# A change to a kernel

A Trainium2 kernel in raw Bass. Each change is traced through the code before it is run; then its result is given, and at the end why.

## The inputs

From the reference program:

~~~python
D_MODEL = 1024
BATCH = 1
SEQ = 256
DEPTH = 1
CHUNK = 64
Q_BLOCK = 128
POOL_WINDOWS = (2, 4, 8, 16)
N_POOL_GROUPS = len(POOL_WINDOWS)
POOL_WIDTH = D_MODEL // 2
POOL_GROUP = POOL_WIDTH // N_POOL_GROUPS
N_HEADS = 4
HEAD_DIM = D_MODEL // 16
V_HEAD_DIM = 2 * HEAD_DIM
QK_WIDTH = N_HEADS * 2 * HEAD_DIM
ATTN_WIDTH = N_HEADS * V_HEAD_DIM
ROT_DIM = HEAD_DIM // 4
ROPE_THETA = 500000.0
N_BRANCHES = 2
IN_WIDTH = POOL_WIDTH + 2 * QK_WIDTH + ATTN_WIDTH + N_BRANCHES * D_MODEL
N_EXPERTS = 32
TOP_K = 4
D_EXPERT = D_MODEL
SWIGLU_LIMIT = 7.0
SWIGLU_ALPHA = 1.702
NORM_EPS = 1e-6
kernel_name = "hybrid_pool_diffattn_moe_block"
_drawn_inputs = setup_inputs
def setup_inputs(seed: int = 0) -> dict:
    key = jax.random.key(seed)
    ks = jax.random.split(key, 26)
    f32 = jnp.float32
    nrm = lambda k, shape, sc: jax.random.normal(k, shape, f32) * sc
    L, D, E, F = DEPTH, D_MODEL, N_EXPERTS, D_EXPERT
    return {
        "x": nrm(ks[0], (BATCH, SEQ, D), 1.0),
        "mix_norm_g": 1.0 + nrm(ks[1], (L, D), 0.05),
        "w_in": nrm(ks[2], (L, D, IN_WIDTH), D ** -0.5),
        "b_branch_gate": nrm(ks[3], (L, N_BRANCHES * D), 0.02),
        "pool_w": nrm(ks[4], (L, N_POOL_GROUPS, POOL_GROUP, POOL_GROUP), POOL_GROUP ** -0.5),
        "pool_scale": 1.0 + nrm(ks[5], (L, POOL_WIDTH), 0.1),
        "pool_up": nrm(ks[6], (L, POOL_WIDTH, D), POOL_WIDTH ** -0.5),
        "q_norm_g": 1.0 + nrm(ks[7], (L, HEAD_DIM), 0.05),
        "k_norm_g": 1.0 + nrm(ks[8], (L, HEAD_DIM), 0.05),
        "lambda_q1": nrm(ks[9], (L, HEAD_DIM), 0.1),
        "lambda_k1": nrm(ks[10], (L, HEAD_DIM), 0.1),
        "lambda_q2": nrm(ks[11], (L, HEAD_DIM), 0.1),
        "lambda_k2": nrm(ks[12], (L, HEAD_DIM), 0.1),
        "subln_g": 1.0 + nrm(ks[13], (L, V_HEAD_DIM), 0.05),
        "attn_up": nrm(ks[14], (L, ATTN_WIDTH, D), ATTN_WIDTH ** -0.5),
        "w_out": nrm(ks[15], (L, D, D), D ** -0.5),
        "ffn_norm_g": 1.0 + nrm(ks[16], (L, D), 0.05),
        "router_w": nrm(ks[17], (L, D, E), D ** -0.5),
        "router_b": nrm(ks[18], (L, E), 0.01),
        "exp_w_gate": nrm(ks[19], (L, E, D, F), D ** -0.5),
        "exp_b_gate": nrm(ks[20], (L, E, F), 0.02),
        "exp_w_up": nrm(ks[21], (L, E, D, F), D ** -0.5),
        "exp_b_up": nrm(ks[22], (L, E, F), 0.02),
        "exp_w_down": nrm(ks[23], (L, E, F, D), F ** -0.5),
        "exp_b_down": nrm(ks[24], (L, E, D), 0.02),
    }
def setup_inputs(seed=0):
    import zlib
    import numpy as np
    out = dict(_drawn_inputs(seed))
    spreads = {}
    factors = {'b_branch_gate': 3.16,
     'lambda_k1': 5.419,
     'exp_b_gate': 7.054,
     'exp_b_up': 8.0,
     'exp_b_down': 6.691}
    for name, (base, spread) in spreads.items():
        noise = np.random.default_rng([zlib.crc32(name.encode()), seed]).standard_normal(out[name].shape)
        drawn = base * np.exp(spread * noise) if base else spread * noise
        out[name] = __import__('jax').numpy.asarray(drawn.astype(out[name].dtype))
    for name, factor in factors.items():
        out[name] = (out[name] * factor).astype(out[name].dtype)
    return out
~~~

## The kernel

This version passes the check below. Parts that the changes do not touch are left out, as marked.

~~~python
from contextlib import ExitStack
import numpy as np
import concourse.bass as bass
from concourse import mybir
ALU = mybir.AluOpType
ACT = mybir.ActivationFunctionType
AX = mybir.AxisListType
F32 = mybir.dt.float32
F32R = mybir.dt.float32r
BF16 = mybir.dt.bfloat16
I32 = mybir.dt.int32
P = 128
D = 1024
S = 256
NT = S // P
NC = D // P
# ... lines 17 to 23 left out
E = 32
# ... lines 25 to 31 left out
HALF = 512
# ... lines 33 to 37 left out
UNROLL = 5
STEPS = E // UNROLL - 1
PIECES_PER_EXPERT = 6
MATRICES = 3
HOLDS = 5
HOLD = 2 * PIECE
# ... lines 44 to 61 left out
def build(nc, A, consts, out):
    with ExitStack() as ctx:
        def sb(name, shape, dt=F32):
            return ctx.enter_context(nc.sbuf_tensor(name, shape, dt))
        def sem(name):
            return ctx.enter_context(nc.semaphore(name))
# ... lines 68 to 82 left out
        def part(n):
            at = taken[0]
# ... lines 85 to 87 left out
        def rounded(at, n):
            return arena_r[:, at:at + n]
        places = {}
        hold_front = part(HOLD)
# ... lines 92 to 113 left out
        places["hT"] = taken[0]
        hT = part(NC * S).rearrange("p (c s) -> p c s", c=NC)
        places["q"] = taken[0]
        qT = part(HEADS * S).rearrange("p (h s) -> p h s", h=HEADS)
        places["k"] = taken[0]
        kT = part(HEADS * S).rearrange("p (h s) -> p h s", h=HEADS)
        places["gate"] = taken[0]
        gate = part(2 * NC * S).rearrange("p (c s) -> p c s", c=2 * NC)
        places["x"] = taken[0]
        xt = part(NT * D).rearrange("p (t d) -> p t d", t=NT)
# ... lines 124 to 126 left out
        four_rows = part(E)
        part_logit = part(S)
        of_expert = part(2 * E).rearrange("p (h e) -> p h e", h=2)
        def pair(hi, lo, chunks):
# ... lines 131 to 137 stand in the diff
        late_place = gate[:, NC:, :].rearrange("p c s -> p (c s)")
        junk = gate[:, NC:, :].rearrange("p (t c) s -> p t (c s)", t=NT)
        taken[0] = places["hT"]
        part(3 * HALF)
        bias_rows = rounded(places["hT"], 3 * HALF).rearrange("p (k n) -> p k n", k=3)
        bias_cols = arena[:, places["x"]:places["x"] + 2 * F].rearrange("q (k p h c) -> q h k p c", k=2, h=2, c=4)
        bias_raw = arena[:, places["x"]:places["x"] + 2 * F].rearrange("q (k n) -> q k n", k=2)
# ... lines 145 to 148 left out
        assert taken[0] == places["q"]
        x2T = part(NC * S).rearrange("p (c s) -> p c s", c=NC)
        taken[0] = places["q"]
# ... lines 152 to 154 left out
        places["expert"] = taken[0]
        part(P)
        next_e = rounded(places["expert"], P).rearrange("p (h s) -> p h s", h=2)
# ... lines 158 to 196 left out
        hgate = small[:, 168:184]
# ... lines 198 to 218 left out
        matrix_in = [sem(f"matrix_in{k}") for k in range(HOLDS)]
        lower_in = [sem(f"lower_in{k}") for k in range(HOLDS)]
        up31_in = [sem(f"up31_in{i}") for i in range(3)]
        down31_in = [sem(f"down31_in{i}") for i in range(5)]
        clamp_first = sem("clamp_first")
        act_first = sem("act_first")
# ... lines 225 to 231 stand in the diff
        x_again = sem("x_again")
        con_in = sem("con_in")
        rows_in = sem("rows_in")
        mix_in = sem("mix_in")
# ... lines 236 to 281 left out
        merged = sem("merged")
        m_hi = sem("m_hi")
        m_lo = sem("m_lo")
        wo_done = sem("wo_done")
# ... lines 286 to 311 left out
        comb_ready = sem("comb_ready")
        comb_T = sem("comb_T")
        weights_ready = sem("weights_ready")
# ... lines 315 to 320 stand in the diff
        pick_ready = sem("pick_ready")
        first_pick = sem("first_pick")
        gathered = sem("gathered")
# ... lines 324 to 357 left out
        def wo_count(t, half, part=0):
            return WO_ORDER.index((t, half, part)) + 1
        def wo_columns(t, half, part):
            return (HALF + QUARTER * part, QUARTER) if (t, half) == (1, 1) else (HALF * half, HALF)
        def wo_sum(t, half, part=0):
            bank = 4 if part else 4 + 2 * t + half
            return ps[:, bank, 0:wo_columns(t, half, part)[1]]
# ... lines 365 to 379 left out
        def split_slot(n, wide=False):
            return tuple(as_chunks(ap, wide) for ap in split_piece(n))
        def by_columns(ap):
            return ap.rearrange("p (q c n) -> p c q n", q=2, c=NC)
        def hold(k):
            if k == 0:
                return hold_front.rearrange("p (h x) -> p h x", h=2)
            return ring[:, 2 * (k - 1):2 * k, :]
        def hold_chunks(k):
            return hold(k).rearrange("p h (c n) -> p h c n", c=4)
        def landings(k):
            return len([n for n in range(k, MATRICES * E, HOLDS) if n not in TAIL])
        PASS = MATRICES * UNROLL
        PAIR = MATRICES * (E - 2)
        FINE = E - 5
        GATE30, UP30, GATE31, DOWN30, UP31, DOWN31 = range(PAIR, PAIR + 6)
# ... lines 396 to 402 stand in the diff
            if n < PAIR:
                return divmod(n, MATRICES)
            return ((E - 2, 0), (E - 2, 1), (E - 1, 0), (E - 2, 2), (E - 1, 1), (E - 1, 2))[n - PAIR]
        h_split = tuple(ring_r[seat[H_SLOT]][:, NC * S * i:NC * S * (i + 1)].rearrange("p (c s) -> p c s", c=NC)
# ... lines 407 to 414 left out
        strips = ([("qkv", i) for i in range(6)] + [("u", g) for g in range(NG)]
                  + [("gate", c) for c in range(NC - 1)] + [("group", i) for i in range(2)] + [("gate", NC - 1)]
                  + [("pup", c) for c in range(NC)] + [("gate", NC + c) for c in range(NC)]
                  + [("aup", c) for c in range(NC)])
        strip_no = {s: n for n, s in enumerate(strips)}
        def strip_bank(s):
            return ps[:, strip_no[s] % 2, :]
        def strip_wait(eng, s):
            eng.wait_ge(strip_done, strip_no[s] + 1)
        def strip_release(ins, s):
            ins.then_inc(strip_free[strip_no[s] % 2], 1)
        def strip_read(eng, s):
            eng.wait_ge(strip_free[strip_no[s] % 2], strip_no[s] // 2 + 1)
        def front_piece_free(eng, n):
            last = {Q_P: ("qkv", 1), K_P: ("qkv", 3), V_P: ("qkv", 5), U_P: ("u", 3), GA_P: ("gate", 3),
                    GA_P + 1: ("gate", 7), PUP_P: ("pup", NC - 1), GB_P: ("gate", 11), GB_P + 1: ("gate", 15),
# ... lines 431 to 433 left out
            else:
                eng.wait_ge(wo_done, wo_count(1, n - WO_P, n - WO_P))
        @block.sync
        def _(sp):
            def weights_of(n):
                return A[("exp_w_gate", "exp_w_up", "exp_w_down")[matrix(n)[1]]][0]
            def flat_rows(n, expert=None):
                src = weights_of(n).rearrange("e (p r) n -> p e (r n)", p=P)
                return src[:, bass.ds(matrix(n)[0] if expert is None else expert, 1), :].rearrange("p e x -> p (e x)")
            def by_halves(n, expert=None):
# ... lines 444 to 456 stand in the diff
                expert = base + in_pass
                if not halves:
                    sp.dma_start(hold(k).rearrange("p h x -> p (h x)"), flat_rows(n, expert)).then_inc(matrix_in[k], 16)
                    return
                src = by_halves(n, expert)
                if n in TAIL:
                    for signal, c0, c1 in zip(TAIL_IN[n], TAIL[n], TAIL[n][1:]):
                        if c0 == 4:
                            sp.wait_ge(piece_done, of_round + both_halves)
                        half, first = divmod(c0, 4)
                        columns = slice(D * first, D * (first + c1 - c0))
                        sp.dma_start(hold(k)[:, half, columns], src[:, half, columns]).then_inc(signal, 16)
                    return
                sp.dma_start(hold(k)[:, 0, :], src[:, 0, :]).then_inc(matrix_in[k], 16)
                sp.wait_ge(piece_done, of_round + both_halves)
                sp.dma_start(hold(k)[:, 1, :], src[:, 1, :]).then_inc(lower_in[k], 16)
            def load_first_holds():
                for n in range(1, HOLDS - 1):
# ... lines 475 to 500 stand in the diff
                        load_matrix(r, step * UNROLL, n)
                for n in range(PASS * STEPS, MATRICES * E):
                    load_matrix(r, 0, n)
            sp.dma_start(xt[:, 0, :], A["x"][0, 0:P, :]).then_inc(x_in[0], 16)
            r0, src = rows[0]
            sp.dma_start(prow[r0:r0 + src.shape[0], :], src).then_inc(mix_in, 16)
            sp.dma_start(xt[:, 1, :], A["x"][0, P:S, :]).then_inc(x_in[1], 16)
# ... lines 508 to 510 left out
            for n, src in enumerate(front):
# ... lines 512 to 518 left out
                if n == WO1:
                    land = by_columns(ring[:, seat[n % LAND], :])
                    sp.dma_start(land[:, :, 0, :], src[:, :, 0:QUARTER]).then_inc(slot_in[n % LAND], 16)
                    sp.dma_start(land[:, :, 1, :], src[:, :, QUARTER:]).then_inc(right_cut_in, 16)
                else:
                    sp.dma_start(front_slot(n, wide=src.shape[1] == 4), src).then_inc(slot_in[n % LAND], 16)
                if n == WO_P:
                    sp.wait_ge(o_T, NT)
                    whole_gate, halves_down = flat_rows(0), by_halves(HOLDS)
                    sp.dma_start(hold_front[:, 0:6 * D], whole_gate[:, 0:6 * D]).then_inc(matrix_in[0], 16)
                    sp.dma_start(hold(0)[:, 1, 2 * D:], halves_down[:, 1, 2 * D:]).then_inc(lower_in[0], 16)
# ... lines 530 to 560 left out
        def _(pe):
            mm, tr = nc.tensor.matmul, nc.tensor.transpose
            ALL = slice(None)
# ... lines 564 to 568 left out
            def mm3(dst, a, b, start, stop):
                mm(dst, a[0], b[1], start=start, stop=False)
                mm(dst, a[1], b[0], start=False, stop=False)
                return mm(dst, a[0], b[0], start=False, stop=stop)
            def both(ops, *at):
                return tuple(ap[at] for ap in ops)
# ... lines 575 to 743 left out
            def project(t, half, part=0, within=()):
                for m in range(NC):
# ... lines 746 to 748 left out
                    if t == 0 and half == 0:
                        pe.wait_ge(m_hi, m + 1)
                        pe.wait_ge(m_lo, m + 1)
                    if half == 1:
                        if t == 0 and m % 4 == 0:
                            split_wait(WO1, m // 4 + PARTS // 2)
                        cuts = slice(0, 2) if t == 0 else part
                        columns_of = tuple(by_columns(ap)[:, m, cuts] for ap in split_piece(WO1))
                    else:
# ... lines 758 to 764 stand in the diff
                pe.wait_ge(x2_ready, wo_count(t, q))
                for c in range(4):
                    last = tr(ps[:, 2 * t + q, P * c:P * (c + 1)],
                              xt[:, t, P * (4 * q + c):P * (4 * q + c + 1)], ident)
                last.then_inc(x2_T, 1)
            def turn_quarter(part):
                pe.wait_ge(x2_ready, wo_count(1, 1, part))
# ... lines 772 to 830 left out
            def turn(bank, src):
                for c in range(4):
                    last = tr(ps[:, bank, P * c:P * (c + 1)], src[:, P * c:P * (c + 1)], ident)
                return last
            def scatter_tile(t, y, weights, signal=None, fresh=False):
                for half in range(2):
                    rows = slice(BLOCK * half, BLOCK * (half + 1))
# ... lines 838 to 843 left out
                for t in range(NT):
                    last = scatter_tile(t, y, weights, signal, fresh)
                return last
# ... lines 847 to 852 stand in the diff
                        for chunk, work in between:
                            if 4 * half + c == chunk:
                                work()
                        if n in TAIL:
# ... lines 857 to 869 stand in the diff
                            elif halved(n, rolled=not isinstance(step, int)):
                                pe.wait_ge(lower_in[at], r * (16 * lowers(at, MATRICES * E)) + step * (16 * lowers(at, PASS))
                                           + 16 * lowers(at, n + 1))
# ... lines 873 to 880 stand in the diff
                            else:
                                moved = row.rearrange("q (p h c) -> q h p c", h=2, c=4)[:, to]
                            last = mm(ps[BLOCK * to:BLOCK * (to + 1), bank, :], src[:, c, half, :], moved,
                                      start=(fresh and half == 0 and c == 0), stop=(half == 1 and c == 3),
                                      skip_group_check=True)
                        if first_pass and n < HOLDS and c == 1:
                            last.then_inc(quarter_done, 1)
                    last.then_inc(piece_done, 1)
# ... lines 889 to 935 left out
            def last_pair(r):
# ... lines 937 to 965 left out
                def last_scatter(t, q):
                    at = slice(HALF // 2 * q, HALF // 2 * (q + 1))
# ... lines 968 to 1005 left out
        def _(act):
            fn = nc.scalar.activation
            act.dma_start(con[:], consts).then_inc(con_in, 16)
            for r0, src in rows[1:]:
                act.dma_start(prow[r0:r0 + src.shape[0], :], src).then_inc(rows_in, 16)
# ... lines 1011 to 1013 left out
            for t in range(NT):
                act.wait_ge(x_in[t], 16)
                fn(junk[:, t, :], xt[:, t, :], ACT.Square, accum_out=ss[:, t:t + 1]).then_inc(x_sq, 1)
                act.wait_ge(x_var, t + 1)
                fn(rstd[:, t:t + 1], var[:, t:t + 1], ACT.Sqrt).then_inc(x_std, 1)
            def hi_part(n, q):
# ... lines 1020 to 1027 left out
                nc.scalar.copy(quarter(hi, q), quarter(ring[:, seat[n % LAND], :], q)).then_inc(w_hi, 1)
# ... lines 1029 to 1031 left out
            for t in range(NT):
                for q in range(2):
                    act.wait_ge(normed_T, 2 * t + q + 1)
                    place = (slice(None), slice(4 * q, 4 * q + 4), slice(P * t, P * (t + 1)))
                    nc.scalar.copy(h_split[0][place], h_normed[place]).then_inc(h_hi, 1)
            hi_parts(K_P)
            for i in range(4):
# ... lines 1039 to 1048 left out
                strip_release(fn(squares[:, i % 2, :], strip_bank(s), ACT.Square), s)
                act.wait_ge(qk_var, i + 1)
                fn(qrs[:, i, :], qrs[:, i, :], ACT.Sqrt).then_inc(qk_std, 1)
            hi_parts(U_P)
            for t in range(NT):
                s = ("qkv", 4 + t)
                strip_wait(act, s)
                strip_release(nc.scalar.copy(vtok[:, t, :], strip_bank(s)), s)
# ... lines 1057 to 1059 left out
            fn(lam2, lam2, ACT.Exp).then_inc(lam_exp, 1)
            for t in range(NT):
                act.wait_ge(qk_T, t + 1)
                nc.scalar.copy(qT[:, :, P * t:P * (t + 1)],
                               ps[:, 4 + t, :].rearrange("p (h s) -> p h s", h=HEADS)).then_inc(q_moved, 1)
            def u_copy(g):
                s = ("u", g)
                strip_wait(act, s)
                strip_release(nc.scalar.copy(uT[:, g, PAD:], strip_bank(s)[:, 0:S]), s)
# ... lines 1069 to 1075 stand in the diff
                    strip_wait(act, s)
                    if i == 0:
                        act.wait_ge(pooled, NG)
                    for g in range(2):
                        last = fn(y_split[0][:, 2 * i + g, :], strip_bank(s)[:, S * g:S * (g + 1)], ACT.Copy,
                                  scale=phalf[:, 2 * i + g:2 * i + g + 1])
# ... lines 1082 to 1087 left out
            def head_squares(t):
                act.wait_ge(o_done, HEADS * (t + 1))
                if t == 0:
                    nc.scalar.copy(otok[:, t, :], ps[:, 3, :])
                fn(junk[:, t, 0:HALF], ps[:, 3, :], ACT.Square).then_inc(o_ready, 1)
            for step in range(STEPS_ATT):
# ... lines 1094 to 1104 left out
                if 1 <= step <= len(units):
                    t, h = units[step - 1]
                    act.wait_ge(diff_T, step)
                    nc.scalar.copy(diffT[:, (step - 1) % 2, 0:P * (t + 1)], ps[:, 2, 0:P * (t + 1)]).then_inc(diffT_ready, 1)
# ... lines 1109 to 1115 left out
            fn(ors, ors, ACT.Sqrt).then_inc(o_std, 1)
            hi_parts(GB_P + 1)
            act.wait_ge(bias_in, 16 * 12)
            for half in range(2):
                rows_at = slice(2 * E * half, 2 * E * (half + 1))
                nc.scalar.copy(bias_rows[rows_at, 0:2, :].rearrange("q k (p c) -> q k p c", c=4),
                               bias_cols[rows_at, half]).then_inc(bias_hi, 1)
            nc.scalar.copy(bias_rows[:, 2, :], down_raw).then_inc(bias_hi, 1)
# ... lines 1124 to 1126 left out
            for t in range(NT):
                act.wait_ge(o_T, t + 1)
                fn(o_split[0][:, :, P * t:P * (t + 1)], ps[:, 2 + t, :].rearrange("p (h s) -> p h s", h=HEADS), ACT.Copy,
                   scale=subln8).then_inc(o_hi, 1)
            hi_parts(WO_P)
            for c in range(NC + 4, 2 * NC):
                gate_tanh(c)
# ... lines 1134 to 1140 stand in the diff
                if count > 1:
                    act.wait_ge(x2_sq, count - 1)
                at, width = wo_columns(t, half, part)
                fn(junk2[:, 0:width], xt[:, t, at:at + width], ACT.Square,
                   accum_out=ss2_last if part else ss2[:, t, half:half + 1]).then_inc(x2_sq, 1)
            def root2(t):
                act.wait_ge(x2_var, 2 * t + 1)
                act.wait_ge(x2_sq, wo_count(t, 1, t))
                fn(rstd[:, t:t + 1], ss2_last if t else ss2[:, 0, 1:2], ACT.Sqrt, scale=1.0 / D,
                   bias=ss_more if t else ss[:, 0:1]).then_inc(x2_std, 1)
            def move_gathered():
                nc.scalar.copy(h_got.rearrange("q (c p) -> q p c", c=4),
                               ps[:, 6, :].rearrange("q (p c) -> q p c", c=4)).then_inc(hg_ready, 1)
            fn(scrap[:, 1:2], scrap[:, 0:1], ACT.Sqrt)
# ... lines 1155 to 1159 left out
            nc.scalar.copy(x2T[:, 4:8, 0:P], ps[:, 1, :].rearrange("p (c s) -> p c s", c=4)).then_inc(x2T_odd, 1)
            act.wait_ge(part_done, 1)
            nc.scalar.copy(part_logit, ps[:, 0, 0:S]).then_inc(part_moved, 1)
# ... lines 1163 to 1167 left out
            for t in range(NT):
                fn(expo[:, t, :], logit[:, t, :], ACT.Exp, bias=negtop[:, t:t + 1]).then_inc(top_exp, 1)
# ... lines 1170 to 1172 left out
            nc.scalar.copy(pickT, ps[:, 5, 0:S]).then_inc(pickT_ready, 1)
            act.wait_ge(rounds_ready, 1)
            rounds = act.value_load(rounds_i[0:1, 0:1], min_val=1, max_val=ROUNDS)
            def expert(r, step, j):
                base = step * UNROLL
                done = r * E + base
                act.wait_ge(g_ready, done + (j + 1))
                fn(sig, g1, ACT.Sigmoid, scale=ALPHA).then_inc(sig_ready, 1)
# ... lines 1181 to 1183 left out
                nc.scalar.copy(actT.rearrange("p c h s -> p (c h s)"), ps[:, 7, :]).then_inc(actT_ready, 1)
                act.wait_ge(piece_done, done * PIECES_PER_EXPERT + (PIECES_PER_EXPERT * j + 6))
                act.wait_ge(pick_T, done + (j + 1))
                act.wait_ge(rows_added, r * (E - 2) + base + (j + 1))
                nc.scalar.copy(pickT, ps[:, 5, 0:S]).then_inc(pickT_ready, 1)
                nc.scalar.copy(y_e, ps[:, 7, :]).then_inc(y_ready, 1)
            def last_pair(r):
# ... lines 1191 to 1193 left out
                fn(sig, g1, ACT.Sigmoid, scale=ALPHA).then_inc(sig_ready, 1)
# ... lines 1195 to 1197 left out
                nc.scalar.copy(actT.rearrange("p c h s -> p (c h s)"), ps[:, 7, :]).then_inc(actT_ready, 1)
                act.wait_ge(pick_T, i + 1)
                nc.scalar.copy(pickT, ps[:, 5, 0:S]).then_inc(pickT_ready, 1)
                act.wait_ge(g_ready, i + 2)
                fn(sig, g1, ACT.Sigmoid, scale=ALPHA).then_inc(sig_ready, 1)
                act.wait_ge(piece_done, pieces + 2 * (DOWN30 + 1))
                nc.scalar.copy(y_e, ps[:, 7, :]).then_inc(y_ready, 1)
                act.wait_ge(pick_T, i + 2)
                nc.scalar.copy(last_pickT, ps[:, 6, 0:S]).then_inc(pickT_ready, 1)
                turned = last_actT.rearrange("p c h s -> p (c h s)")
                act.wait_ge(turn_first, r + 1)
                nc.scalar.copy(turned[:, 0:2 * P], ps[:, 4, 0:2 * P]).then_inc(actT_first, 1)
                act.wait_ge(act_T, i + 2)
                nc.scalar.copy(turned[:, 2 * P:], ps[:, 6, 2 * P:]).then_inc(actT_ready, 1)
                act.wait_ge(piece_done, pieces + 2 * (DOWN31 + 1))
                nc.scalar.copy(last_y[:, 0:HALF // 2], ps[:, 7, 0:HALF // 2]).then_inc(y_first, 1)
                nc.scalar.copy(last_y[:, HALF // 2:], ps[:, 7, HALF // 2:]).then_inc(y_ready, 1)
# ... lines 1215 to 1227 left out
            for t in range(NT):
                act.wait_ge(scattered, rounds * (2 * NT) + (2 * t + 1))
                nc.scalar.copy(y_out[:, t, 0:HALF], ps[:, 2 * t, :]).then_inc(act_out_ready, 1)
            act.wait_ge(act_out_ready, NT)
            act.dma_start(out[0, P:S, 0:HALF], y_out[:, 1, 0:HALF]).then_inc(out_done, 16)
        @block.gpsimd
        def _(pool):
# ... lines 1235 to 1239 left out
            gp = nc.gpsimd
            own(gp.memset(uT[:, :, 0:PAD], 0.0))
            gp.memset(mask_q[:, 0:CHUNK], 1.0).then_inc(mask_ready, 1)
            gp.memset(mask_q[:, CHUNK:], 0.0).then_inc(mask_ready, 1)
            gp.memset(mask_k[:], MASKED).then_inc(mask_ready, 1)
            pool.wait_ge(mask_ready, 3)
            gp.memset(four[:], NEVER).then_inc(four_ready, 1)
            pool.wait_ge(four_ready, 1)
            pool.wait_ge(con_in, 16)
            gp.tensor_copy(counts[:], con[:, C_TRI:C_TRI + 2 * P].rearrange("p (k n) -> p k n", k=2)).then_inc(counts_ready, 1)
            pool.wait_ge(counts_ready, 1)
            for g in range(NG):
                strip_read(pool, ("u", g))
                cur = uT[:, g, :]
                for k in range(g + 1):
                    lo, shift = (2 << k) - 1, 1 << k
                    nxt = sums[:, k % 2, :]
                    own(gp.tensor_tensor(nxt[:, lo:], cur[:, lo:], cur[:, lo - shift:S + PAD - shift], ALU.add))
                    cur = nxt
                gp.tensor_scalar(pT[:, g, 16:], cur[:, PAD + 16:], 1.0 / (2 << g), None, ALU.mult)
                own(gp.tensor_tensor(pT[:, g, 0:16], cur[:, PAD:PAD + 16], con[:, C_INV + 16 * g:C_INV + 16 * g + 16],
                                     ALU.mult))
# ... lines 1262 to 1268 stand in the diff
            pool.wait_ge(comb_ready, 1)
            pool.wait_ge(piece_done, 2)
            gp.tensor_copy(y_e, bias_rows[:, 2, :].bitcast(F32)).then_inc(y_ready, 1)
        @block.vector
        def _(dve):
# ... lines 1274 to 1286 left out
            for t in range(NT):
                dve.wait_ge(x_sq, t + 1)
                v.tensor_scalar(var[:, t:t + 1], ss[:, t:t + 1], 1.0 / D, EPS, ALU.mult, ALU.add).then_inc(x_var, 1)
# ... lines 1290 to 1332 left out
            v.tensor_reduce(lam2, lamv[:, 0:2, :], AX.X, ALU.add).then_inc(lam_sum, 1)
            for i in range(4):
# ... lines 1335 to 1339 left out
                if w == 0:
                    v.scalar_tensor_tensor(out=qrs[:, i, :], in0=qss[:, i, :], scalar=1.0 / HD,
                                           in1=qeps[:, t:t + 1].broadcast_to([P, 8]), op0=ALU.mult,
                                           op1=ALU.add).then_inc(qk_var, 1)
                else:
                    v.tensor_scalar(qrs[:, i, :], qss[:, i, :], 1.0 / HD, EPS, ALU.mult, ALU.add).then_inc(qk_var, 1)
# ... lines 1346 to 1357 left out
                v.tensor_tensor(z[:, :, 8:16], z[:, :, 8:16], ropeb[:, :, 8:16], ALU.add).then_inc(qk_ready, 1)
# ... lines 1359 to 1374 left out
            for step in range(len(units)):
# ... lines 1376 to 1384 left out
                v.scalar_tensor_tensor(out=diff[:, b, 0:keys], in0=prob[:, b, 1, 0:keys], scalar=ratio[:, step:step + 1],
                                       in1=prob[:, b, 0, 0:keys], op0=ALU.mult, op1=ALU.add).then_inc(diff_ready, 1)
# ... lines 1387 to 1390 left out
            for i in range(2):
                s = ("group", i)
                dve.wait_ge(y_hi, i + 1)
                for g in range(2):
                    k = 2 * i + g
                    last = v.scalar_tensor_tensor(out=y_split[1][:, k, :], in0=strip_bank(s)[:, S * g:S * (g + 1)],
                                                  scalar=phalf[:, k:k + 1],
                                                  in1=y_split[0][:, k, :].bitcast(F32), op0=ALU.mult, op1=ALU.subtract)
                strip_release(last, s)
            lo_part(GB_P, 1)
            own(head_sums(1))
            v.scalar_tensor_tensor(out=ors, in0=oss, scalar=1.0 / VD, in1=oeps, op0=ALU.mult, op1=ALU.add).then_inc(o_var, 1)
# ... lines 1403 to 1408 left out
                    v.tensor_tensor(z, full, wide(ors[:, HEADS * t:HEADS * (t + 1)], [P, HEADS, VD], 2),
                                    ALU.mult).then_inc(o_normed, 1)
            for m in range(NC):
# ... lines 1412 to 1419 stand in the diff
                    head_norms()
            lo_parts(GB_P + 1)
            dve.wait_ge(bias_hi, 3)
            for half in range(2):
                rows_at = slice(2 * E * half, 2 * E * (half + 1))
                rounded_rows = bias_rows[rows_at, 0:2, :].rearrange("q k (p c) -> q k p c", c=4)
                v.scalar_tensor_tensor(out=rounded_rows, in0=rounded_rows.bitcast(F32), scalar=con[rows_at, C_MINUS:C_MINUS + 1],
                                       in1=bias_cols[rows_at, half], op0=ALU.mult, op1=ALU.add).then_inc(bias_ready, 1)
            v.scalar_tensor_tensor(out=bias_rows[:, 2, :], in0=bias_rows[:, 2, :].bitcast(F32),
                                   scalar=con[:, C_MINUS:C_MINUS + 1], in1=down_raw, op0=ALU.mult,
                                   op1=ALU.add).then_inc(bias_ready, 1)
            lo_parts(AUP_P)
            for t in range(NT):
                dve.wait_ge(o_hi, t + 1)
                part_t = (slice(None), slice(None), slice(P * t, P * (t + 1)))
                v.scalar_tensor_tensor(out=o_split[1][part_t], in0=ps[:, 2 + t, :].rearrange("p (h s) -> p h s", h=HEADS),
                                       scalar=subln8, in1=o_split[0][part_t].bitcast(F32), op0=ALU.mult,
                                       op1=ALU.subtract).then_inc(o_lo, 1)
            lo_parts(WO_P)
            for m in range(NC):
# ... lines 1440 to 1449 stand in the diff
            v.tensor_tensor(of_expert, by_row[:, :, 0, :], by_row[:, :, 1, :], ALU.add)
            v.tensor_tensor(rw, rw, wide(cols[:, R_FFNG:R_FFNG + NC], [P, NC, E], 2), ALU.mult).then_inc(rw_ready, 1)
            dve.wait_ge(x_again, 16 * NT)
            def residual(t, half, part=0):
                dve.wait_ge(wo_done, wo_count(t, half, part))
                at, width = wo_columns(t, half, part)
                z = xt[:, t, at:at + width]
                v.tensor_tensor(z, z, wo_sum(t, half, part), ALU.add).then_inc(x2_ready, 1)
            def first_half(t):
                dve.wait_ge(x2_sq, wo_count(t, 0))
                v.tensor_scalar(ss[:, t:t + 1], ss2[:, t, 0:1], 1.0 / D, EPS, ALU.mult, ALU.add).then_inc(x2_var, 1)
# ... lines 1461 to 1463 left out
            def third_quarter():
                dve.wait_ge(x2_var, 2)
                dve.wait_ge(x2_sq, wo_count(1, 1, 0))
                v.scalar_tensor_tensor(out=ss_more, in0=ss2[:, 1, 1:2], scalar=1.0 / D, in1=ss[:, 1:2], op0=ALU.mult,
                                       op1=ALU.add).then_inc(x2_var, 1)
# ... lines 1469 to 1533 left out
            v.scalar_tensor_tensor(out=rounds_i[:], in0=cnt, scalar=3.0 * BLOCK, in1=cnt2[:, 1:2],
                                   op0=ALU.is_gt, op1=ALU.add).then_inc(rounds_ready, 1)
# ... lines 1536 to 1552 left out
            def expert(r, step, j):
                base = step * UNROLL
                done = r * E + base
                dve.wait_ge(piece_done, done * PIECES_PER_EXPERT + (PIECES_PER_EXPERT * j + 2))
# ... lines 1557 to 1561 left out
                dve.wait_ge(piece_done, done * PIECES_PER_EXPERT + (PIECES_PER_EXPERT * j + 4))
# ... lines 1563 to 1574 left out
            def last_pair(r):
                i = r * E + E - 2
                pieces = r * (E * PIECES_PER_EXPERT)
                dve.wait_ge(piece_done, pieces + 2 * (GATE30 + 1))
# ... lines 1579 to 1583 left out
                dve.wait_ge(piece_done, pieces + 2 * (UP30 + 1))
# ... lines 1585 to 1588 left out
                dve.wait_ge(piece_done, pieces + 2 * (GATE31 + 1))
# ... lines 1590 to 1593 left out
                dve.wait_ge(piece_done, pieces + 2 * (UP31 + 1))
# ... lines 1595 to 1625 left out
            for t in range(NT):
                dve.wait_ge(scattered, rounds * (2 * NT) + (2 * t + 2))
                v.tensor_copy(y_out[:, t, HALF:D], ps[:, 2 * t + 1, :]).then_inc(dve_out_ready, 1)
# ... lines 1629 to 1646 left out
~~~

## The check

Each version is built for the chip and then run in the instruction-level simulator with its race detector on. The run must end, and the outputs must be finite and agree with the reference within bounds. A version can fail by a data race, a semaphore race, a deadlock, NaN or inf, wrong values, a read of memory that it has not written, or a refusal by the build. The simulator fills memory that was never written with NaN and refuses most reads of bytes that still belong to an earlier tile.

## Change 1, to the kernel above

~~~diff
--- before.py
+++ after.py
@@ -131,7 +131,13 @@
             return tuple(rounded(a, chunks * S).rearrange("p (c s) -> p c s", c=chunks) for a in (hi, lo))
         o_split = pair(places["q"], places["k"], HEADS)
         y_split = pair(places["u"], places["p"], NG)
-        m_split = pair(places["gate"], places["gate"] + NC * S, NC)
+        tiles = gate.rearrange("p c s -> p (c s)").rearrange("p (b t c s) -> p b t c s", b=2, t=NT, c=NC)
+        m_split = tuple(rounded(places["gate"] + NC * S * b, NC * S).rearrange("p (t c s) -> p t c s", t=NT, c=NC)
+                        for b in range(2))
+        def tile_pair(m):
+            return tiles[:, m // NC, :, m % NC, :]
+        def both_tiles(ap):
+            return ap.rearrange("p (t s) -> p t s", t=NT)
         h_normed = gate[:, 0:NC, :]
         filler = rounded(places["gate"], P + HALF)
         early_place = gate[:, 0:NC, :].rearrange("p c s -> p (c s)")
@@ -225,7 +231,6 @@
         turn_first = sem("turn_first")
         actT_first = sem("actT_first")
         y_first = sem("y_first")
-        bias_read = sem("bias_read")
         piece_done = sem("piece_done")
         zero_col = sem("zero_col")
         x_in = [sem(f"x_in{t}") for t in range(NT)]
@@ -315,6 +320,7 @@
         quarter_done = sem("quarter_done")
         quarter_in = [[sem(f"quarter_in{k}_{h}") for h in range(2)] for k in range(HOLDS)]
         last_quarter_in = sem("last_quarter_in")
+        early_rows_in = sem("early_rows_in")
         left_seats_in = sem("left_seats_in")
         right_cut_in = sem("right_cut_in")
         rows_down = sem("rows_down")
@@ -396,7 +402,17 @@
         TAIL = {UP31: (0, 4, 6, 8), DOWN31: (0, 2, 4, 6, 7, 8)}
         TAIL_IN = {UP31: up31_in, DOWN31: down31_in}
         def halved(n, rolled=False):
-            return not rolled and (HOLDS <= n < PASS or n >= MATRICES * FINE)
+            return not rolled and (HOLDS <= n <= 2 * HOLDS or n >= MATRICES * FINE)
+        def moved_up(n, q):
+            if (n, q) == (HOLDS, 0):
+                return early_place
+            if n % HOLDS == 0 and q:
+                k, p = 0, (0, 1, 3)[q - 1]
+            elif q:
+                k, p = n % HOLDS, q - 1
+            else:
+                k, p = (n - 1) % HOLDS, 2 if n % HOLDS == 1 else 3
+            return hold(k)[:, p // 2, 2 * D * (p % 2):2 * D * (p % 2 + 1)]
         def lowers(k, end):
             return len([n for n in range(k, end, HOLDS) if halved(n) and n not in TAIL])
         def matrix(n):
@@ -444,13 +460,17 @@
                 src = weights_of(n).rearrange("e (p h c) n -> p e h c n", p=P, h=2)
                 src = src[:, bass.ds(matrix(n)[0] if expert is None else expert, 1)]
                 return src.rearrange("p e h c n -> p h (e c n)")
+            def quarter_of(n, q):
+                return flat_rows(n)[:, 2 * D * q:2 * D * (q + 1)]
             def load_matrix(r, base, n):
                 k = n % HOLDS
                 in_pass, _m = matrix(n)
                 of_round = r * (E * PIECES_PER_EXPERT) + base * PIECES_PER_EXPERT
                 halves = halved(n, rolled=not isinstance(base, int))
                 first_half, both_halves = 2 * (n - HOLDS) + 1, 2 * (n - HOLDS) + 2
-                if n >= HOLDS or not isinstance(base, int):
+                if not isinstance(base, int):
+                    sp.wait_ge(piece_done, of_round + both_halves + 1)
+                elif n >= HOLDS:
                     sp.wait_ge(piece_done, of_round + (first_half if halves else both_halves))
                 else:
                     sp.wait_ge(piece_done, r * (E * PIECES_PER_EXPERT))
@@ -475,26 +495,47 @@
                     front_piece_free(sp, LEFT_BY[n])
                     sp.dma_start(hold(n).rearrange("p h x -> p (h x)"), flat_rows(n)).then_inc(matrix_in[n], 16)
                 last_seats = by_halves(HOLDS - 1)
+                first_down = by_halves(HOLDS)
+                sp.wait_ge(wo_done, wo_count(0, 1))
+                sp.dma_start(late_place[:, 0:D], flat_rows(0)[:, 6 * D:7 * D]).then_inc(early_rows_in, 16)
+                sp.dma_start(early_place[:, 0:D], first_down[:, 0, 0:D]).then_inc(early_rows_in, 16)
                 sp.wait_ge(wo_done, wo_count(1, 1, 0))
                 sp.dma_start(hold(HOLDS - 1)[:, :, 0:2 * D], last_seats[:, :, 0:2 * D]).then_inc(left_seats_in, 16)
                 sp.wait_ge(wo_done, wo_count(1, 1, 1))
-                sp.dma_start(late_place, flat_rows(0)[:, 6 * D:]).then_inc(last_quarter_in, 16)
+                sp.dma_start(late_place[:, D:], flat_rows(0)[:, 7 * D:]).then_inc(last_quarter_in, 16)
                 sp.dma_start(hold(HOLDS - 1)[:, :, 2 * D:], last_seats[:, :, 2 * D:]).then_inc(matrix_in[HOLDS - 1], 16)
-                first_down = by_halves(HOLDS)
-                sp.dma_start(early_place, first_down[:, 0, 0:2 * D]).then_inc(quarter_in[0][0], 16)
+                sp.dma_start(early_place[:, D:], first_down[:, 0, D:2 * D]).then_inc(quarter_in[0][0], 16)
                 sp.wait_ge(quarter_done, 1)
-                sp.dma_start(hold(0)[:, 0, 0:2 * D], first_down[:, 0, 2 * D:]).then_inc(matrix_in[0], 16)
-                sp.wait_ge(quarter_done, 2)
-                sp.dma_start(hold(0)[:, 1, 0:2 * D], first_down[:, 1, 0:2 * D]).then_inc(quarter_in[0][1], 16)
+                sp.dma_start(moved_up(HOLDS, 1), quarter_of(HOLDS, 1)).then_inc(matrix_in[0], 16)
+                sp.wait_ge(piece_done, 1)
+                sp.dma_start(moved_up(HOLDS, 2), quarter_of(HOLDS, 2)).then_inc(quarter_in[0][1], 16)
                 for n in range(HOLDS + 1, 2 * HOLDS):
-                    k, src = n % HOLDS, by_halves(n)
-                    for half in range(2):
-                        sp.wait_ge(quarter_done, 2 * k + half + 1)
-                        sp.dma_start(hold(k)[:, half, 0:2 * D], src[:, half, 0:2 * D]).then_inc(quarter_in[k][half], 16)
-                        sp.wait_ge(piece_done, 2 * k + half + 1)
-                        sp.dma_start(hold(k)[:, half, 2 * D:], src[:, half, 2 * D:]).then_inc((matrix_in, lower_in)[half][k], 16)
+                    k = n % HOLDS
+                    if k == 1:
+                        sp.wait_ge(quarter_done, 2)
+                    else:
+                        sp.wait_ge(piece_done, 2 * k)
+                    sp.dma_start(moved_up(n, 0), quarter_of(n, 0)).then_inc(quarter_in[k][0], 16)
+                    sp.wait_ge(quarter_done, 2 * k + 1)
+                    sp.dma_start(moved_up(n, 1), quarter_of(n, 1)).then_inc(matrix_in[k], 16)
+                    sp.wait_ge(piece_done, 2 * k + 1)
+                    sp.dma_start(moved_up(n, 2), quarter_of(n, 2)).then_inc(quarter_in[k][1], 16)
+                    sp.wait_ge(quarter_done, 2 * k + 2)
+                    sp.dma_start(moved_up(n, 3), quarter_of(n, 3)).then_inc(lower_in[k], 16)
+                sp.wait_ge(piece_done, 2 * HOLDS)
+                sp.dma_start(moved_up(2 * HOLDS, 0), quarter_of(2 * HOLDS, 0)).then_inc(quarter_in[0][0], 16)
+                sp.wait_ge(piece_done, 2 * HOLDS + 2)
+                sp.dma_start(hold_front[:, 0:4 * D], flat_rows(2 * HOLDS)[:, 2 * D:6 * D]).then_inc(matrix_in[0], 16)
+                sp.dma_start(moved_up(2 * HOLDS, 3), quarter_of(2 * HOLDS, 3)).then_inc(lower_in[0], 16)
+                for n in range(2 * HOLDS + 1, PASS):
+                    k = n % HOLDS
+                    sp.wait_ge(piece_done, 2 * (n - HOLDS) + 1)
+                    sp.dma_start(moved_up(n, 0), quarter_of(n, 0)).then_inc(quarter_in[k][0], 16)
+                    sp.wait_ge(piece_done, 2 * (n - HOLDS) + 2)
+                    sp.dma_start(hold(k).rearrange("p h x -> p (h x)")[:, 0:6 * D],
+                                 flat_rows(n)[:, 2 * D:]).then_inc(matrix_in[k], 16)
             def load_round(r):
-                for n in range(2 * HOLDS if isinstance(r, int) else HOLDS, PASS):
+                for n in range(PASS if isinstance(r, int) else HOLDS, PASS):
                     load_matrix(r, 0, n)
                 with sp.Fori(1, STEPS) as step:
                     for n in range(PASS):
@@ -758,7 +799,7 @@
                         if t == 0 and m % 2 == 0:
                             split_wait(WO_P, m // 2)
                         columns_of = both(split_slot(WO_P), ALL, m)
-                    last = mm3(wo_sum(t, half, part), both(m_split, ALL, m, slice(P * t, P * (t + 1))), columns_of,
+                    last = mm3(wo_sum(t, half, part), both(m_split, ALL, t, m), columns_of,
                                start=(m == 0), stop=(m == NC - 1))
                 last.then_inc(wo_done, 1)
             def turn_half(t, q):
@@ -847,6 +888,7 @@
             def product(r, step, n, bank, src, between=(), fresh=False):
                 at = n % HOLDS
                 first_pass = isinstance(r, int) and isinstance(step, int)
+                moved_on = first_pass and HOLDS <= n < 3 * HOLDS
                 by_quarters = first_pass and HOLDS <= n < 2 * HOLDS
                 for half in range(2):
                     for c in range(4):
@@ -857,13 +899,14 @@
                             for landed, c0 in zip(TAIL_IN[n], TAIL[n]):
                                 if 4 * half + c == c0:
                                     pe.wait_ge(landed, r * 16 + 16)
-                        if by_quarters and c == 0:
-                            pe.wait_ge(quarter_in[at][half], 16)
+                        if c == 0 and (by_quarters or moved_on and half == 0):
+                            pe.wait_ge(quarter_in[at][half], 16 * (n // HOLDS))
                         if n == HOLDS - 1 and first_pass and half == 0 and c == 0:
                             pe.wait_ge(left_seats_in, 16)
                         if n == 0 and first_pass and half == 1 and c == 2:
+                            pe.wait_ge(early_rows_in, 32)
                             pe.wait_ge(last_quarter_in, 16)
-                        if n not in TAIL and c == (2 if by_quarters else 0):
+                        if n not in TAIL and c == (2 if moved_on else 0):
                             if half == 0:
                                 pe.wait_ge(matrix_in[at], r * (16 * landings(at)) + step * (16 * PASS // HOLDS)
                                            + 16 * (n // HOLDS + 1))
@@ -873,8 +916,8 @@
                         row = hold_chunks(at)[:, half, c, :]
                         if n == 0 and first_pass and half == 1 and c >= 2:
                             row = late_place[:, D * (c - 2):D * (c - 1)]
-                        elif n == HOLDS and first_pass and half == 0:
-                            row = early_place[:, D * c:D * (c + 1)] if c < 2 else hold_chunks(at)[:, 0, c - 2, :]
+                        elif moved_on:
+                            row = moved_up(n, 2 * half + c // 2)[:, D * (c % 2):D * (c % 2 + 1)]
                         for to in range(2):
                             if matrix(n)[1] == 2:
                                 moved = row[:, HALF * to:HALF * (to + 1)]
@@ -1069,7 +1112,7 @@
             def gate_tanh(c):
                 s = ("gate", c)
                 strip_wait(act, s)
-                strip_release(fn(gate[:, c, :], strip_bank(s)[:, 0:S], ACT.Tanh, bias=hgate[:, c:c + 1], scale=0.5), s)
+                strip_release(fn(tile_pair(c), both_tiles(strip_bank(s)[:, 0:S]), ACT.Tanh, bias=hgate[:, c:c + 1], scale=0.5), s)
             def group_hi():
                 for i in range(2):
                     s = ("group", i)
@@ -1134,7 +1177,7 @@
             hi_parts(WO_P + 1)
             for m in range(NC):
                 act.wait_ge(merged, m + 1)
-                nc.scalar.copy(m_split[0][:, m, :], gate[:, NC + m, :]).then_inc(m_hi, 1)
+                nc.scalar.copy(m_split[0][:, :, m, :], tile_pair(NC + m)).then_inc(m_hi, 1)
             def squares2(t, half, part=0):
                 count = wo_count(t, half, part)
                 act.wait_ge(x2_ready, count)
@@ -1262,7 +1305,7 @@
                 gp.tensor_tensor(pT[:, g, :], pT[:, g, :], uT[:, g, PAD:], ALU.subtract).then_inc(pooled, 1)
             for m in range(NC):
                 pool.wait_ge(m_hi, m + 1)
-                gp.tensor_tensor(m_split[1][:, m, :], gate[:, NC + m, :], m_split[0][:, m, :].bitcast(F32),
+                gp.tensor_tensor(m_split[1][:, :, m, :], tile_pair(NC + m), m_split[0][:, :, m, :].bitcast(F32),
                                  ALU.subtract).then_inc(m_lo, 1)
             pool.wait_ge(bias_ready, 3)
             pool.wait_ge(logit_done, 1)
@@ -1412,8 +1455,8 @@
                 s = ("pup", m)
                 strip_wait(dve, s)
                 strip_read(dve, ("gate", m))
-                strip_release(v.scalar_tensor_tensor(out=gate[:, m, :], in0=gate[:, m, :], scalar=1.0,
-                                                     in1=strip_bank(s)[:, 0:S], op0=ALU.add, op1=ALU.mult), s)
+                strip_release(v.scalar_tensor_tensor(out=tile_pair(m), in0=tile_pair(m), scalar=1.0,
+                                                     in1=both_tiles(strip_bank(s)[:, 0:S]), op0=ALU.add, op1=ALU.mult), s)
                 if m in (1, 2):
                     lo_part(GB_P, m + 1)
                 if m == 4:
@@ -1440,10 +1483,10 @@
                 s = ("aup", m)
                 strip_wait(dve, s)
                 strip_read(dve, ("gate", NC + m))
-                strip_release(v.scalar_tensor_tensor(out=gate[:, NC + m, :], in0=gate[:, NC + m, :], scalar=1.0,
-                                                     in1=strip_bank(s)[:, 0:S], op0=ALU.add, op1=ALU.mult), s)
+                strip_release(v.scalar_tensor_tensor(out=tile_pair(NC + m), in0=tile_pair(NC + m), scalar=1.0,
+                                                     in1=both_tiles(strip_bank(s)[:, 0:S]), op0=ALU.add, op1=ALU.mult), s)
                 strip_read(dve, s)
-                v.tensor_tensor(gate[:, NC + m, :], gate[:, m, :], gate[:, NC + m, :], ALU.add).then_inc(merged, 1)
+                v.tensor_tensor(tile_pair(NC + m), tile_pair(m), tile_pair(NC + m), ALU.add).then_inc(merged, 1)
             lo_parts(WO_P + 1)
             by_row = ident.rearrange("p (h q e) -> p h q e", h=2, q=2)
             v.tensor_reduce(four_rows, ident.rearrange("p (g e) -> p e g", g=4), AX.X, ALU.add)
~~~

### Trace

1. The diff in order.
 - `tiles`, `tile_pair`: new views of `gate`; `both_tiles` rearranges a strip to match. `m_split` becomes [p, t, c, s] over the same 4096 floats.
 - `bias_read` goes and `early_rows_in` comes, so the semaphore count is unchanged.
 - `halved` now covers n = 5..10 and n >= 81. `moved_up(n, q)` places quarter q (2D floats) of matrices 5..14.
 - Loader: `load_matrix` waits one piece more when `base` is a register. The first 15 matrices are loaded by hand, and `load_round` starts at PASS for an int r.
 - PE: `project` indexes `m_split` by (t, m). `product` gets `moved_on`, waits on `quarter_in` at 16 * (n // 5), and takes rows from `moved_up`.
 - ACT, Pool, DVE: gate reads and writes go through `tile_pair`.

2. Shapes. `tiles` is b=2, t=2, c=8, s=128, so 4096 floats, equal to 16 * 256. `tile_pair(m)` is [P, 2, 128] at offsets 128m and 1024+128m of half m // 8. `both_tiles(strip_bank(s)[:, 0:S])` is also [P, 2, 128], as is `m_split[0][:, :, m, :]`. `both(m_split, ALL, t, m)` yields [P, 128]. Pool touches only SBUF here. The layouts agree.

3. Does the new gate layout collide with `junk`? `head_squares(1)` writes `junk[:, 1, 0:HALF]`, offsets 1024..1535 of the second half, now the t=1 parts of chunks NC..NC+3. An earlier `gate_tanh(NC)` would be destroyed. Strip ("gate", NC) follows the eight pup strips, and its bank is released by the DVE pup loop. That loop is issued after `own(head_sums(1))` and `o_var`, and the GB_P lo parts for m = 1, 2 are made inside it. The body of `head_sums` is left out; its use as the reader of the squares follows from `o_ready` and `oss`. With the `own` wait, the tanh comes after the junk write. `h_normed` must be split before the qkv strips can finish, long before gate strip 0. The uses of `filler` are left out.

4. May t=0 space be loaded after `wo_done >= wo_count(0, 1)`? Tile 0 of each `m_split` half is offsets 0..D-1. PE completes matmuls in program order, and `project(0, 0)` is the one that waits for `m_hi` and `m_lo`, so it comes first. By (0,1) both tile 0 products are finished, and so are the ACT and Pool accesses. `late_place[:, 0:D]` and `early_place[:, 0:D]` are free. `early_rows_in` gets 16 + 16 and PE waits for 32, the full total. The D..2D parts wait for (1,1,1). Row 6 goes to `late_place[:, 0:D]` and row 7 to the rest, as the reads expect.

5. Placement by `moved_up`, writing Hk.p for quarter p of hold k.
 - n=5: early, H0.0, H0.1, H0.3. H0.0 is loaded after `quarter_done` 1, H0.1 after `piece_done` 1, and H0.3 by the earlier `lower_in[0]` transfer.
 - n=6: H0.2 after `quarter_done` 2, then H1.0, H1.1, H1.2 after quarter 3, piece 3, quarter 4.
 - n=7: H1.3 after piece 4, then H2.0..2. n=9: H3.3 after piece 8, then H4.0..2.
 - n=10: H4.3 after piece 10, then H0.0, H0.1, H0.3 after piece 12, when matrix 5 is finished.
 - n=11: H0.2 after piece 13 (first half of 6), H1.0..2 after 14. n=14: H3.3 after 19, H4.0..2 after 20.
 Each overwritten quarter has been read.

6. The rolled loop. Step 1, n=0 waits 30 - 10 + 2 + 1 = 23: matrix 10 complete, and the first half of 11, which uses H0.2. n=1 waits 25, n=2 waits 27, n=3 waits 29, each covering the borrowed p3. n=4 waits 31, the first half of matrix 15, already loaded by n=0 of the step. No cycle arises: the awaited piece belongs to a matrix queued earlier. The tail from 75 uses int base 0 and plain waits.

7. Semaphore totals. `matrix_in[0]`: matrices 0, 5, 10 add 16 each, and PE waits 16, 32, 48. `lower_in[0]`: 5 and 10, waits 16 and 32, equal to `lowers(0, n+1)`. `lower_in[1..4]`: once each, for 6..9. Matrices 11..14 add nothing there and PE does not wait. In later rounds `load_matrix` halves, of the first 15 matrices, exactly 5..10, so the counts match. `quarter_in[k][0]` totals 32 after two matrices, `quarter_in[k][1]` totals 16.

8. Is the reuse of `quarter_in[k][0]` ordered with its waits? For k=1 the second transfer (n=11) is issued after `piece_done` 13. That piece is the first half of matrix 6, whose c=0 began with `pe.wait_ge(quarter_in[1][0], 16)`. The earlier wait is therefore passed first. k=2..4 go the same way at 15, 17, 19.

9. For k=0 the first increment is `early_place[:, D:]` with `quarter_in[0][0]`. The second is matrix 10's quarter 0, issued after `sp.wait_ge(piece_done, 2 * HOLDS)`, that is 10. Piece 10 is the second half of matrix 4. PE's wait for 16 on this semaphore stands at matrix 5, half 0, c=0, after piece 10. So the second DMA may be issued, and may increment, before PE has passed the wait for the first.

10. Does anything else prove that the first transfer had landed? SP never waits on `quarter_in`. The waits that `product` makes before matrix 5 are on `early_rows_in`, `last_quarter_in`, `left_seats_in` and `matrix_in`, all other semaphores. `quarter_done` 1..10 and `piece_done` 1..10 come from matrices 0..4, none of which reads `early_place[:, D:]`. Sharing the SP queue does not help: the Trainium skill's page "DMA: Bandwidth & Descriptors" says that completion is not FIFO per issuing engine, and that two DMAs in flight on one semaphore let early engine completions of the later fill the count of the earlier. The wait for 16 can therefore be met by a mixture, while part of `early_place[:, D:2D]` has yet to arrive and is read at c=1.

11. In simulated time the first transfer was probably finished five matrices earlier, so the values would likely be right. Nothing in the semaphore graph requires it, however, and a detector working on ordering sees two unordered increments able to meet one wait. The same missing edge leaves the `early_place[:, D:2D]` read unproved, a consequence of the same fault.

12. Other places. `merged` reads `tile_pair(m)` before `m_hi` lets that space be overwritten, since ACT waits `merged >= m + 1`. For n=10..14, q1 and q2 are covered by the `matrix_in` wait at half 0, c=2, and q3 of 10 by `lower_in[0] >= 32`. Any left-out use of `bias_read` cannot be checked.

13. Weighing: layout, quarter placement, release counts and totals all close. The one open place is `quarter_in[0][0]`, where matrix 10's increment is released by piece 10 although the wait it must follow belongs to piece 11. The forecast is a semaphore race reported on that semaphore; the doubt is whether the detector credits queue order on SP.

Verdict before the run: it fails with a semaphore race (chance of passing: 22 in 100).

### Result

The version failed with a semaphore race.

~~~text
SemaphoreRace: PE (I-2143) waits for semaphore $218 quarter_in0_0 >= 16, which can be met by SP (I-121) (incremented it to 16) and also by SP (I-159) (incremented it to 32): on hardware the wait may pass after either.
~~~

## Trying a fix

Step 9 found it: SP (I-121) is the `early_place[:, D:]` load and SP (I-159) matrix 10's quarter 0, both on `quarter_in0_0`. The later load needs `piece_done` 11, whose half of matrix 5 begins with PE (I-2143)'s wait for 16; piece 10 comes before that wait.

~~~diff
--- before.py
+++ after.py
@@ -523,5 +523,5 @@
                     sp.wait_ge(quarter_done, 2 * k + 2)
                     sp.dma_start(moved_up(n, 3), quarter_of(n, 3)).then_inc(lower_in[k], 16)
-                sp.wait_ge(piece_done, 2 * HOLDS)
+                sp.wait_ge(piece_done, 2 * HOLDS + 1)
                 sp.dma_start(moved_up(2 * HOLDS, 0), quarter_of(2 * HOLDS, 0)).then_inc(quarter_in[0][0], 16)
                 sp.wait_ge(piece_done, 2 * HOLDS + 2)
~~~

Piece 11 follows the wait for 16, so matrix 10's increment is ordered behind it, as the releases at 13, 15, 17 and 19 already are for holds 1 to 4. No cycle arises: every quarter that the first half of matrix 5 reads is queued earlier. Totals and places stay the same. The remaining doubt is a later fault in the rolled loop or in left-out lines. Chance of passing: 86 in 100.

The patched version passed the check.

The run confirms the new release at piece 11; the patched version was not run on a chip. The patch cures the fault: only the load of `early_place[:, D:]` can now meet the wait for 16. It gives up some overlap, since matrix 10's quarter 0 may no longer load during the first half of matrix 5, although its place is free after piece 10. The printed lines show no other place to mend.

## Why change 1 failed

For a wait for at least a count, an increment that it does not count is safe when it is ordered after the wait, or after the increments that it does count. Here it was ordered after neither. Before the change, `quarter_in[0][0]` had one increment, so the wait had one source.

The Trainium skill's page "DMA: Bandwidth & Descriptors" makes the hazard real on a chip, where a mixed count could let PE read `early_place[:, D:]` too soon; the long gap makes that unlikely in time.

The trace in hindsight. The forecast was right, and step 9 decided it; step 10 found no other proof on the printed lines. Step 6 says that the tail from 75 uses "plain waits", but `n >= MATRICES * FINE` is n >= 81, so 81 to 95 are halved and wait for `first_half`. Step 2's offsets 128m and 1024+128m hold only for m < 8: within half m // 8 they are 128(m % 8) and 1024+128(m % 8), which does not change its conclusion. Step 10's list of PE waits before matrix 5, step 3 on `head_sums`, and step 4 on tile order rest partly on left-out lines. The result settles step 13's doubt about queue order on SP: the detector gives it no credit for the order of these two increments. The patched version keeps every shared `quarter_in` semaphore and gives k=0 the kind of release that step 8 found for k=1 to 4, so the read of `early_place[:, D:2D]` in step 10 is proved as well.

To carry over. When a DMA reuses a completion semaphore on which some wait counts only the previous increments, check that what releases it proves one of two things: that the consumer has passed its wait for the previous increments, or that those increments have all arrived. Here piece 10, the piece just before the wait, proved neither, and piece 11 proves the first.
